# A change to a kernel

A Trainium2 kernel in raw Bass. Each change is traced through the code before it is run; then its result is given, and at the end why.

## The inputs

From the reference program:

~~~python
D_MODEL = 2048
BATCH = 1
SEQ = 128
DEPTH = 1
DEC_BATCH = 1
DEC_SEQ = 512
PAST_LEN = 128
GRID_W = 64
HEAD_DIM = 128
N_DIFF_HEADS = 8
DIFF_QK_DIM = HEAD_DIM // 2
N_GQA_HEADS = 8
N_GQA_KV_HEADS = 2
GQA_GROUP = N_GQA_HEADS // N_GQA_KV_HEADS
MIX_WIDTH = (N_DIFF_HEADS + N_GQA_HEADS) * HEAD_DIM
DIFF_QK_W = N_DIFF_HEADS * 2 * DIFF_QK_DIM
DIFF_V_W = N_DIFF_HEADS * HEAD_DIM
GQA_Q_W = N_GQA_HEADS * HEAD_DIM
GQA_KV_W = N_GQA_KV_HEADS * HEAD_DIM
IN_PROJ_W = 2 * DIFF_QK_W + DIFF_V_W + GQA_Q_W + 2 * GQA_KV_W
N_EXPERTS = 16
CAPACITY_FACTOR = 2
D_EXPERT = D_MODEL // 2
Q_BLOCK = 128
ROPE_THETA = 10000.0
NORM_EPS = 1e-6
N_MOD = 6
kernel_name = "hybrid_diff_gqa_ec_diffusion_step"
~~~

The reference program's inputs, by name, type and shape:

~~~text
x_prompt: float32 [1, 128, 2048]
x_sample: float32 [1, 512, 2048]
c: float32 [1, 2048]
cache_diff_k: float32 [1, 1, 128, 8, 2, 64]
cache_diff_v: float32 [1, 1, 128, 8, 128]
cache_gqa_k: float32 [1, 1, 128, 2, 128]
cache_gqa_v: float32 [1, 1, 128, 2, 128]
c_ctx: float32 [2048]
norm1_g: float32 [1, 2048]
norm2_g: float32 [1, 2048]
w_mod: float32 [1, 2048, 12288]
b_mod: float32 [1, 12288]
w_in: float32 [1, 2048, 4608]
w_out: float32 [1, 2048, 2048]
diff_lambda_q1: float32 [1, 64]
diff_lambda_k1: float32 [1, 64]
diff_lambda_q2: float32 [1, 64]
diff_lambda_k2: float32 [1, 64]
diff_subln_g: float32 [1, 128]
gqa_q_norm_g: float32 [1, 128]
gqa_k_norm_g: float32 [1, 128]
w_router: float32 [1, 2048, 16]
w_expert_gate: float32 [1, 16, 2048, 1024]
w_expert_up: float32 [1, 16, 2048, 1024]
w_expert_down: float32 [1, 16, 1024, 2048]
final_norm_g: float32 [2048]
~~~

## The kernel

This version passes the check below. Parts that the changes do not touch are left out, as marked.

~~~python
import math
from contextlib import ExitStack
import numpy as np
import concourse.bass as bass
from concourse import mybir
from concourse.alu_op_type import AluOpType as ALU
F32 = mybir.dt.float32
F32R = mybir.dt.float32r
BF16 = mybir.dt.bfloat16
U32 = mybir.dt.uint32
ACT = mybir.ActivationFunctionType
AX = mybir.AxisListType.X
P = 128
D = 2048
KC = D // P
LAT, CTX = 512, 128
TOK = LAT + CTX
NT = TOK // P
TL = LAT // P
PAST = 128
NB = 512
HD = 128
DH, GH, KVH = 8, 8, 2
HEADS = DH + GH
GRP = GH // KVH
PROJ = 4608
VW = DH * HD + KVH * HD
NE = 16
DE = 1024
CL, CX = 2 * LAT // NE, 2 * CTX // NE
CAP = CL + CX
EPS = 1e-6
LAM_INIT = 0.8 - 0.6 * math.exp(-0.3 * 0)
GRID_W = 64
DQ = HD // 2
SLOT = 2048
HALF = 1024
RING_A, RING_B, RING_M, RING_O = 4, 2, 2, 4
PLACES = 8
HI_B = 3
HI_D = 3
RING_E = 12
RING_U = RING_E // 2
# ... lines 44 to 50 stand in the diff
KEY_BLOCKS = (8, 2, 3)
HALVES = 8 * len(ORDER)
PARTS = [(0, 2), (2, 4), (6, 4), (10, 4), (14, 2)]
PART_CHUNKS = [2 * size for _, size in PARTS]
PART_AT = [sum(PART_CHUNKS[:i]) for i in range(len(PARTS) + 1)]
GROUPS = ["A0", "A1", "A2", "A3", "A4", 2, 3, 4]
N_MODA = 2 * KC
assert PART_AT[-1] == N_MODA
N_MAC = 2 * KC
N_PAIRED = N_MODA + N_MAC
MACS_AT = [(), tuple(range(2, 16, 2)), tuple(range(0, 16, 2)), (0, 4, 6, 8, 10, 12, 14, 15),
           (*range(0, 16, 2), 15)] + [()] * 4
N_HALF = 2 * KC
HALVES_AT = [()] * 5 + [tuple(range(1, 16)), tuple(range(16)), (2,), ()]
HALF_FILLS = [len(range(i, N_HALF, 3)) for i in range(3)]
assert sum(map(len, MACS_AT)) == N_MAC and sum(map(len, HALVES_AT)) == N_HALF
LATE_AT = {1: 3, 2: 3, 3: 3, 4: 3, 5: 3, 6: 1, 7: 2, 8: 2, 9: 3, 10: 3, 11: 3, 12: 3,
           13: 3, 14: 3, 15: 2, 16: 2, 17: 3, 18: 3, 19: 3, 20: 3, 21: 3, 22: 3, 23: 2, 24: 2}
# ... lines 69 to 98 left out
    at, after = {}, []
# ... lines 100 to 197 left out
    order = [("mod", n) for n in range(4)] + [("proj", 0)]
# ... lines 199 to 205 left out
    n = 0
    for s in XP:
        if s == step:
            return n
        n += 1
XP_TOTAL = len(XP)
ROPED = [(b, t) for b in ROWS_BLOCKS for t in range(NT) if b >= 6 or t < TL]
def proj_count(b, t):
    return ORDER.index(b) * NT + t + 1
def build(nc, a, laid, outs):
    (x_prompt, x_sample, cvec, cache_dk, cache_dv, cache_gk, cache_gv, c_ctx, norm1_g, norm2_g, w_mod, b_mod,
     lq1, lk1, lq2, lk2, subln_g, qn_g, kn_g, w_router, final_g) = a
    y_prompt, y_sample, new_dk, new_dv, new_gk, new_gv = outs
    rope, w_mod_q, w_in_b, w_out_b, w_expert = laid
    ctx = ExitStack()
    with ctx:
        def sb(name, shape, dt=F32):
            return ctx.enter_context(nc.sbuf_tensor(name, shape, dt))
# ... lines 224 to 230 stand in the diff
        H0 = 0
        L0 = H0 + KC * TOK
        Q0 = L0 + KC * TOK
        K0 = Q0 + HEADS * TOK
        R0 = K0 + (DH + KVH) * (TOK + PAST)
        W0 = R0 + RING_B * SLOT
        B0 = W0 + HI_B * HALF
        END = B0 + 6016
        M0 = Q0 + DH * TOK
        def rounded_views(stage, runs):
            views, at_word = {}, 0
            with ExitStack() as laid:
                for name, offset, count, words in sorted(runs, key=lambda r: r[1]):
                    if offset > at_word:
                        laid.enter_context(nc.sbuf_tensor(f"{stage}_below_{name}", [P, offset - at_word], F32R))
                    views[name] = [laid.enter_context(nc.sbuf_tensor(f"{stage}_{name}{i}", [P, words], F32R))
                                   for i in range(count)]
                    at_word = offset + count * words
            return views
        OUT_AT = [R0, R0 + SLOT, K0 + HI_D * HALF, K0 + HI_D * HALF + SLOT]
        E_LAST = W0 + 7040
        UNIT_AT = [R0 + NB, L0 + SLOT, L0 + 3 * SLOT, K0, K0 + 2 * SLOT, L0 - SLOT]
        E_AT = [u + SLOT * i for u in UNIT_AT for i in range(2)]
        assert len(E_AT) == RING_E and E_LAST + SLOT == END and K0 + 4 * SLOT == R0 + NB and R0 + NB + 2 * SLOT == W0 + NB
        parts_B = rounded_views("B", [("x_hi", H0, KC, TOK), ("x_lo", L0, KC, TOK), ("w_lo", R0, RING_B, SLOT),
                                      ("w_hi", W0, HI_B, HALF)])
        parts_D = rounded_views("D", [("oT_hi", H0, HEADS, TOK), ("oT_lo", L0, HEADS, TOK), ("w_hi", K0, HI_D, HALF),
                                      ("w_lo2", OUT_AT[2], 1, SLOT), ("w_lo3", OUT_AT[3], 1, SLOT),
                                      ("w_lo0", OUT_AT[0], 1, SLOT), ("w_lo1", OUT_AT[1], 1, SLOT)])
        arena = sb("arena", [P, END])
        def at(off, *dims):
            v = arena[:, off:off + int(np.prod(dims))]
            if len(dims) == 2:
                v = v.rearrange("p (a b) -> p a b", a=dims[0])
            elif len(dims) == 3:
                v = v.rearrange("p (a b c) -> p a b c", a=dims[0], b=dims[1])
            elif len(dims) == 4:
                v = v.rearrange("p (a b c d) -> p a b c d", a=dims[0], b=dims[1], c=dims[2])
            return v
        xrows = at(Q0, NT, D)
        xT = at(L0, KC, TOK)
        junkA = at(W0, D)
        vrows = at(H0 + RING_A * SLOT, P)[0:32, :]
        brows = at(H0 + RING_A * SLOT + 128, P)[0:96, :]
        lamv = at(K0 + (DH + KVH - 1) * (TOK + PAST), 2, 2, DQ)
        prows = at(H0 + RING_A * SLOT + 256, 2 * P)[0:24, :]
        cdk_rows = at(H0 + RING_A * SLOT + 512, DH * HD)
        cgk_rows = at(H0 + RING_A * SLOT + 1536, KVH * HD)
        grows = at(H0 + RING_A * SLOT + 1792, P)[0:33, :]
        x_full = at(B0 + 4096, TOK)
# ... lines 281 to 283 left out
        assert 2 * D <= DH * TOK
        qT = at(Q0, HEADS, TOK)
        kT = at(K0, DH + KVH, TOK + PAST)
        V = at(H0, NT + 1, VW)
        assert (NT + 1) * VW == 12 * TOK
# ... lines 289 to 296 left out
        E = at(W0, 2, 2, TOK)
        PT = at(W0 + 2560, 2, TOK)
        orows = [at(W0 + 3840, HEADS, HD), at(H0 + 12 * TOK, HEADS, HD),
                 at(W0 + 6912, HEADS, HD)]
        assert 12 * TOK + HEADS * HD <= KC * TOK and W0 + 6912 + HEADS * HD <= END
        osq = at(W0 + 5888, DH * HD)
        oT = at(L0, HEADS, TOK)
        x1 = at(Q0, NT, D)
        G1 = at(W0, 2, D)
        gtmp = at(W0 + 4096, NB)
        LATE_BUF = [E_LAST, E_LAST + NB, K0 + HI_D * HALF + 2 * SLOT]
        assert LATE_BUF[2] + NB <= R0
        late_acc = at(E_LAST + 2 * NB, 2, NB)
        g2rows = at(E_LAST, P)
        logits_T = at(E_LAST + P, 3 * P)
        junkD = at(W0 + 4608, NB // 2).bitcast(BF16)
        wr = at(W0 + 4864, KC, NE)
        wrm = at(W0 + 5120, KC, 2, NE)
        logit = at(W0 + 5632, NT, NE)
        aff = at(W0 + 5712, NT, NE)
        tail_T = [at(W0 + 6304, NB)] + [at(W0 + 2048 + NB * i, NB) for i in range(3)] + [at(H0 + 6928, NB)]
        r_rows = at(W0 + 1280, NT, P)
        x1_cols = bass.AP(tensor=arena[:, :].tensor, offset=arena[:, Q0:END].offset,
                          ap=[[END, P], [1, (NT - 1) * D + P], [P, KC]])
        by_kind = at(W0 + 6816 + P, 3, NE)
# ... lines 322 to 328 stand in the diff
        xL = at(H0 + 3344, KC, CL)
        xC = at(H0 + 4368, KC, CXP)
        sg = [at(W0 + NB, NB), at(W0 + 2 * NB, NB), at(W0 + 6400, NB)]
        hid = [at(W0 + 3 * NB, DE // 4), at(W0 + 3 * NB + DE // 4, DE // 4), at(W0 + 6144, DE // 4)]
        assert W0 + 6400 + NB <= E_LAST
        FIRST = [(0, 2, 3), (2, 4, 7), (6, 6, 4), (12, 4, 5)]
        CTX_AHEAD = 6
        hT = [at(H0 + 6928 + DE // 4 * g, 8, 32) for g in range(3)]
        row_of, tile_of, off_of = [at(H0 + 7696 + NE * i, NE)[0:CAP, :] for i in range(3)]
        offs = at(H0 + 7744, CAP)[0:NE, :].bitcast(U32)
        xrow_out = at(H0 + 4880, D)
        ctx_rows = at(H0 + 4880, 3 * NB)
        assert 4880 + D <= 6928 and L0 - SLOT == H0 + 8192
        G2 = at(W0 + 2048, D)
        fgB = at(E_LAST, D)
        junkF = at(E_AT[1], D)
        finals = [x1[:, t, :] for t in range(NT)]
        ident = sb("ident", [P, P])
        vecT = sb("vecT", [P, 65])
        sublnT = sb("sublnT", [P, 1])
        bmodT = sb("bmodT", [P, 96])
        cT = sb("cT", [P, KC, 32])
        ctmp = sb("ctmp", [P, 32])
        pick = sb("pick", [P, 64])
        modT = sb("modT", [P, 6, 2, KC])
        A1 = sb("A1", [P, 2, KC])
        A2 = sb("A2", [P, 2, KC])
        lams = sb("lams", [P, 2])
        lame = sb("lame", [P, 2])
        neglam = sb("neglam", [P, 1])
        mhalf = sb("mhalf", [P, 8])
        ssx = sb("ssx", [P, NT])
        rstd = sb("rstd", [P, NT])
        ssg = sb("ssg", [P, NT, 4])
        rg = sb("rg", [P, NT, 4])
        mx = sb("mx", [P, 2])
        nmax = sb("nmax", [P, 4, 2])
        ssum = sb("ssum", [P, 4, 2])
        rsum = sb("rsum", [P, 4, 2])
        coef = sb("coef", [P, 1])
        sso = sb("sso", [P, 2, DH])
        ro = sb("ro", [P, 2, DH])
# ... lines 371 to 377 stand in the diff
        lmax = sb("lmax", [P, NT])
        affT = at(E_LAST + NB, LAT // 2)[0:4 * NE, :]
        vals = at(W0 + LAT, CL)[0:4 * NE, :]
        idx = at(W0 + LAT + CL, CL)[0:4 * NE, :].bitcast(U32)
        idxf = at(W0 + LAT + 2 * CL, CL)[0:4 * NE, :]
        slots = at(W0 + LAT + 3 * CL, 2, 2, NE)[0:CL]
        later = at(W0 + LAT + 4 * CL, NE)[0:CL, :]
        moved = at(W0 + LAT + 4 * CL + NE, NE)[0:CL, :]
        flip = at(W0 + LAT + 5 * CL, CL)[0:CL, :]
        aff32 = at(W0 + 1024, TL, 2 * NE)
        assert LAT + 6 * CL <= 1024 and 2 * NE <= CL and 4 * NE == CL
        gateC = sb("gateC", [CAP, NE])
        idxC = sb("idxC", [CAP, NE + 1], U32)
        gcol = sb("gcol", [CAP, 1])
        tok_id = sb("tok_id", [P, 1])
        ssf = sb("ssf", [P, NT])
        ssr, rrow = ms2[0:CAP, 0:2], ms2[0:CAP, 2:3]
        rf = sb("rf", [P, NT])
        ps = ctx.enter_context(nc.psum_tensor("ps", [P, 8 * 512], F32))
        def bank(i, n=1):
            return ps[:, 512 * i:512 * (i + n)]
# ... lines 399 to 413 left out
        g2_stored = sem("g2_stored")
# ... lines 415 to 434 left out
        flip_ready = sem("flip_ready")
# ... lines 436 to 448 left out
        bias_in = sem("bias_in")
# ... lines 450 to 474 left out
        ot_taken = sem("ot_taken")
        out_done = sem("out_done")
        out_taken = sem("out_taken")
        x1_done = sem("x1_done")
        x1_squared = sem("x1_squared")
        rt_done = sem("rt_done")
        rt_taken = sem("rt_taken")
        logits_done = sem("logits_done")
        router_w = sem("router_w")
        wr_in = sem("wr_in")
        cst_done = sem("cst_done")
        cst_taken = sem("cst_taken")
        ms2_ready = sem("ms2_ready")
        rstd2_ready = sem("rstd2_ready")
        route_ready = sem("route_ready")
        lexp_done = sem("lexp_done")
        route_turned = sem("route_turned")
        cols_ready = sem("cols_ready")
# ... lines 493 to 499 stand in the diff
        spread_ready = sem("spread_ready")
        ctx_in = sem("ctx_in")
        xC_ready = sem("xC_ready")
        t1_done = sem("t1_done")
        t1_scaled = sem("t1_scaled")
        xsT_ready = sem("xsT_ready")
        xC_zero = sem("xC_zero")
        lat_done = sem("lat_done")
        sig_done = sem("sig_done")
        hid_ready = sem("hid_ready")
        hT_ready = sem("hT_ready")
        con_out = sem("con_out")
        con_taken = sem("con_taken")
        half_taken = sem("half_taken")
        row_free = sem("row_free")
        y_taken = sem("y_taken")
        gcol_ready = sem("gcol_ready")
        rows_ready = sem("rows_ready")
# ... lines 518 to 536 left out
        def quarter_views(n):
            place = n if n < PLACES else 8 + n % PLACES
            if place in (4, 5, 13, 14):
                half = place - 4 if place < 8 else place - 13
                return at(K0, DH + KVH, TOK + PAST)[:, 4 * half:4 * (half + 1), 0:NB]
# ... lines 542 to 545 left out
            return at(H0 + place * SLOT if place < 4 else Q0 + (place - 8) * SLOT, 4, NB)
# ... lines 547 to 590 left out
        def unit(u):
            t, j = SEQ[u]
            nc_, keys = (2 if j < DH else 1), (LAT + PAST if t < TL else 4 * CTX)
            kh = j if j < DH else DH + (j - DH) // GRP
            scale = (DQ if j < DH else HD) ** -0.5
            return t, j, nc_, keys, kh, scale
# ... lines 597 to 627 left out
        def S_both(u, keys):
            at0 = S_STEP - LAT - P if u == 0 else 0
# ... lines 630 to 635 left out
        def _(sp):
# ... lines 637 to 672 left out
            for cols, src in ((slice(DH * HD, VW), gv_d), (slice(0, NB), dv_d)):
                sp.dma_start(V[:, 0:TL, cols], src[0:LAT, :].rearrange("(t p) c -> p t c", p=P)).then_inc(v_in, 16)
                sp.dma_start(V[:, NT, cols], src[LAT:TOK, :]).then_inc(v_in, 16)
# ... lines 676 to 688 left out
            for c, us in ((13, (0,)), (14, (1,)), (15, (2, 3, 4, 5))):
                after_out(sp, 2 * c + 1)
                if c == 15:
                    sp.wait_ge(early_stored, 96)
                    sp.dma_start(ctx_rows, x1_d[LAT:TOK, 0:3 * NB]).then_inc(ctx_in, 16)
# ... lines 694 to 721 left out
        def _(pe):
# ... lines 723 to 726 left out
            def four_scored(u):
                _, _, comps, _, _, _ = unit(u)
                qs, ks = slice(P * TL, P * NT), slice(LAT + PAST, LAT + PAST + CTX)
# ... lines 730 to 735 left out
            def scores(u):
# ... lines 737 to 744 left out
                if comps == 1:
                    parts = [(0, 0, LAT), (0, LAT, keys)]
                else:
                    parts = [(0, LAT, keys), (1, LAT, keys), (0, 0, 384), (1, P, LAT), (0, 384, LAT), (1, 0, P)]
# ... lines 749 to 758 left out
            for step in STEPS:
# ... lines 760 to 765 left out
                elif kind == "cvec":
                    pe.wait_ge(c_in, 32)
                    b = xp_bank(transposes_before(step))
                    pe.transpose(b[:, 0:32], vrows[:, :], ident[0:32, 0:32]).then_inc(xp_done, 1)
                elif kind == "vectors":
                    pe.wait_ge(small_in, 16 * N_SMALL)
                    b = xp_bank(transposes_before(step))
                    pe.transpose(b[:, 0:33], grows[:, :], ident[0:33, 0:33]).then_inc(xp_done, 1)
                elif kind == "bmod":
                    b = xp_bank(transposes_before(step))
                    pe.transpose(b[:, 0:96], brows[:, :], ident[0:96, 0:96]).then_inc(xp_done, 1)
                elif kind == "paired":
                    b = xp_bank(transposes_before(step))
                    for r in range(2):
                        mm = pe.transpose(b[:, 24 * r:24 * (r + 1)], by_pairs(prows)[:, 0, r, :], ident[0:24, 0:24])
                    mm.then_inc(xp_done, 1)
                elif kind == "cache":
# ... lines 783 to 785 left out
                    for h in range(4 if step[1] < 2 else 2):
                        src = cdk_rows[:, HD * (4 * step[1] + h):HD * (4 * step[1] + h + 1)] if step[1] < 2 \
                            else cgk_rows[:, HD * h:HD * (h + 1)]
                        mm = pe.transpose(b[:, HD * h:HD * (h + 1)], src, ident[:, :])
                    mm.then_inc(xp_done, 1)
                elif kind == "cols":
                    pe.wait_ge(mod_copied, step[1] + 1)
                    b = xp_bank(transposes_before(step))
                    for g in range(PARTS[step[1]][1] if step[1] < len(PARTS) else 4):
                        cols = mstage[:, P * g:P * (g + 1)] if step[1] < len(PARTS) else by_pairs(mstage)[:, g // 2, g % 2, :]
                        mm = pe.transpose(b[:, P * g:P * (g + 1)], cols, ident[:, :])
                    mm.then_inc(xp_done, 1)
                elif kind == "x":
# ... lines 799 to 801 left out
                    for j in range(4):
                        k = 4 * g + j
                        mm = pe.transpose(b[:, P * j:P * (j + 1)], xrows[:, t, P * k:P * (k + 1)], ident[:, :])
# ... lines 805 to 871 left out
                elif kind == "rows":
# ... lines 873 to 878 left out
                    for h in range(2 if blk == 8 else 4):
                        mm = pe.transpose(b[:, HD * h:HD * (h + 1)], prow[:, t, HD * h:HD * (h + 1)], ident[:, :])
                    mm.then_inc(xp_done, 1)
            def prob_transposes(u):
# ... lines 883 to 888 left out
                for b in range(min(4, keys // P)):
                    mm = pe.transpose(four_ps[:, P * b:P * (b + 1)], E[:, u % 2, 0, P * b:P * (b + 1)], ident[:, :])
                if keys > 4 * P:
# ... lines 892 to 894 left out
                    mm = pe.transpose(fifth_ps[:, 0:P], E[:, u % 2, 0, 4 * P:5 * P], ident[:, :])
# ... lines 896 to 915 left out
            def out_transposes(t, r, b):
# ... lines 917 to 921 left out
                for h in range(4):
                    mm = pe.transpose(b[:, HD * h:HD * (h + 1)], orow_of(t)[:, 4 * r + h, :], ident[:, :])
# ... lines 924 to 946 left out
            def raw_transposes(n, t):
# ... lines 948 to 952 left out
                for c in range(4):
                    mm = pe.transpose(bank(5 + i % 2)[:, P * c:P * (c + 1)], rows[:, c // 2, c % 2, :], ident[:, :])
# ... lines 955 to 1033 left out
            for t in range(TL):
                half = slice(2 * NE * (t // 2), 2 * NE * (t // 2 + 1))
                mm = pe.matmul(bank(1)[half, P * (t % 2):P * (t % 2 + 1)], aff32[:, t, :], ident[:, :], start=True, stop=True,
                               skip_group_check=True)
            mm.then_inc(route_turned, 1)
            pe.wait_ge(rstd2_ready, 2)
            pe.wait_ge(rt_taken, 4 * NT)
            for t in range(NT):
                to = bank(6)[:, P * t:P * (t + 1)] if t < TL else bank(3)[:, 2 * P:3 * P]
                mm = pe.matmul(to, r_rows[:, t, :], ident[:, :], start=True, stop=True, skip_group_check=True)
            mm.then_inc(route_turned, 1)
            low, high, ctx = (ident[0:4 * NE, NE * g:NE * (g + 1)] for g in (0, 2, 1))
            for _ in range(14):
                pe.matmul(bank(0)[:, 0:P], ident[:, :], ident[:, :], start=True, stop=True, skip_group_check=True)
            pe.wait_ge(route_ready, 3)
            pe.matmul(bank(5)[:, 0:CX], ctx[:, 0:1].broadcast_to([4 * NE, P]), idxf[:, 0:CX], start=True, stop=True,
                      skip_group_check=True).then_inc(route_turned, 1)
# ... lines 1051 to 1053 left out
            pe.matmul(bank(7)[0:CX, 4 * P - 3 * NE:4 * P - 2 * NE], idxf[:, 0:CX], ctx, start=True, stop=True,
                      skip_group_check=True).then_inc(route_turned, 1)
            for _ in range(6):
                pe.matmul(bank(0)[:, 0:P], ident[:, :], ident[:, :], start=True, stop=True, skip_group_check=True)
# ... lines 1058 to 1064 left out
            def latent_lists():
# ... lines 1066 to 1070 left out
                mm.then_inc(route_turned, 1)
                pe.wait_ge(route_ready, 6)
                pe.wait_ge(flip_ready, 1)
                pe.matmul(bank(4)[0:CL, 0:2 * NE], flip, slots[:, 1].rearrange("p n e -> p (n e)"), start=True, stop=True,
                          skip_group_check=True).then_inc(route_turned, 1)
            def column_places():
                pe.wait_ge(cols_ready, 2)
                pe.wait_ge(cols_ready, 3)
                pe.matmul(bank(7)[0:NE, 3 * P:3 * P + CAP], off_of[:, :], ident[0:CAP, 0:CAP], start=True, stop=True,
                          skip_group_check=True).then_inc(route_turned, 1)
            xs_cols = by_pairs(xs[0:CL, 0:D])
            def gathered_transposes(only):
                for g, (k0, n, b) in enumerate(FIRST):
                    if g not in only:
                        continue
                    pe.wait_ge(gathered, 16)
                    pe.wait_ge(spread_ready, 1)
                    for k in range(k0, k0 + n):
                        mm = pe.matmul(bank(b)[:, CL * (k - k0):CL * (k - k0 + 1)], xs_cols[:, k // 2, k % 2, :],
                                       spread[0:CL, :], start=True, stop=True, skip_group_check=True)
# ... lines 1091 to 1184 left out
        def _(act):
            was_taken(act, 0)
            act.activation(ctmp[:, :], vecT[:, 0:32], ACT.Exp, scale=-1.0).then_inc(silu_exp, 1)
# ... lines 1188 to 1190 left out
            def block_out(b):
# ... lines 1192 to 1195 left out
                for t in range(NT):
                    act.wait_ge(proj_done, NT * o + t + 1)
                    if b == 5:
                        act.activation(V[:, t if t < TL else NT, NB:2 * NB], bank(t), ACT.Copy).then_inc(proj_taken, 1)
# ... lines 1200 to 1206 left out
                    act.activation(prow[:, t, :], bank(t), ACT.Copy).then_inc(proj_taken, 1)
# ... lines 1208 to 1213 left out
            def exps(u):
                t, j, comps, keys, _, scale = unit(u)
# ... lines 1216 to 1218 left out
                if is_four(u):
                    act.activation(four_probs(u), four_probs(u), ACT.Exp, scale=scale).then_inc(exp_done, 1)
                    return
                for c in range(comps):
                    ins = act.activation(E[:, u % 2, c, 0:keys], S_ps(u, c, keys), ACT.Exp,
                                         bias=nmax[:, u % 4, c:c + 1], scale=scale,
                                         accum_out=ssum[:, u % 4, c:c + 1])
                ins.then_inc(exp_done, 1)
            for step in STEPS:
# ... lines 1228 to 1240 left out
                elif kind == "x" and step[2] % 2 == 0:
# ... lines 1242 to 1244 left out
                    act.activation(xT[:, 4 * g:4 * g + 4, P * t:P * (t + 1)], b.rearrange("p (k t) -> p k t", k=4), ACT.Copy)\
                        .then_inc(xp_taken[i % 2], 1)
                elif kind == "modcopy":
# ... lines 1248 to 1254 left out
                    act.activation(mstage[:, 0:n], bank(5)[:, 0:n], ACT.Copy).then_inc(mod_copied, 1)
                elif kind == "split":
# ... lines 1257 to 1261 left out
                    act.activation(w_hi, raw, ACT.Copy).then_inc(w_hi_ready, 1)
                elif kind == "xsplit":
# ... lines 1264 to 1266 left out
                    for v, cols in ((0, slice(0, LAT)), (1, slice(LAT, TOK))):
                        ins = act.activation(parts_B["x_hi"][k][:, cols], xT[:, k, cols], ACT.Identity,
                                             bias=modT[:, 0, v, k:k + 1], scale=A1[:, v, k:k + 1])
# ... lines 1270 to 1272 left out
                elif kind == "rows":
# ... lines 1274 to 1285 left out
                    else:
                        col = P * t if t < TL else LAT + PAST
                        dst = kT[:, 4 * (blk - 2):4 * (blk - 1), col:col + P] if blk < 4 else kT[:, DH:DH + KVH, col:col + P]
                    h = dst.shape[1]
                    act.activation(dst, b[:, 0:h * HD].rearrange("p (h t) -> p h t", h=h), ACT.Copy)\
                        .then_inc(xp_taken[i % 2], 1)
                elif kind == "cache":
# ... lines 1293 to 1295 left out
                    act.activation(kT[:, h0:h0 + n, LAT:LAT + PAST], b[:, 0:n * HD].rearrange("p (h t) -> p h t", h=n),
                                   ACT.Copy).then_inc(xp_taken[i % 2], 1)
            def take_ot(i, b):
# ... lines 1299 to 1303 left out
                if r < 2:
                    act.activation(dst, src, ACT.Copy, scale=sublnT[:, 0:1]).then_inc(ot_taken, 1)
                else:
                    act.activation(dst, src, ACT.Copy).then_inc(ot_taken, 1)
            def take_diff(u):
# ... lines 1309 to 1311 left out
                if is_four(u):
                    inverse = four_stats(u)[2]
                    for i in range(4):
                        ins = act.activation(orow_of(t)[:, j + i, :], O_four[:, i, :], ACT.Copy, scale=inverse[:, i:i + 1])
                    ins.then_inc(diff_taken, 1)
                else:
                    act.activation(orow_of(t)[:, j, :], O_ps, ACT.Copy, scale=rsum[:, u % 4, 0:1]).then_inc(diff_taken, 1)
            def high_out(i):
# ... lines 1320 to 1324 left out
                act.activation(w_hi, raw, ACT.Copy).then_inc(wo_hi, 1)
            def high_head(e):
                act.activation(oT_hi[e][:, :], oT[:, e, :], ACT.Copy).then_inc(o_hi, 1)
            for u in range(UNITS):
# ... lines 1329 to 1338 left out
                ins = act.activation(PT[:, u % 2, 0:min(keys, LAT)], four_ps[:, 0:min(keys, LAT)], ACT.Copy)
                if keys > LAT:
                    ins = act.activation(PT[:, u % 2, LAT:keys], fifth_ps[:, 0:keys - LAT], ACT.Copy)
# ... lines 1342 to 1374 left out
            def take_raw(i):
# ... lines 1376 to 1380 left out
                act.activation(turned_piece(n, t), bank(5 + i % 2), ACT.Copy).then_inc(rt_taken, 1)
            def store_rows(n):
                cols = slice(NB * n, NB * (n + 1))
                for dst in (x1_d, acc_d):
                    act.dma_start(dst[:, cols].rearrange("(t p) n -> p t n", p=P), x1[:, :, cols]).then_inc(early_stored, 16)
            for i in range(HI_D, 32 + HI_D - 1):
                if i < 32:
                    high_out(i)
                n, h = (i - HI_D) // 8, (i - HI_D) % 8
                if n > 0 and h == 0:
                    act.wait_ge(x1_done, NT * n)
                    store_rows(n - 1)
                    squares(n - 1, range(NT))
                if n > 0:
                    for t in RAW_AT.get(h, ()):
                        take_raw(NT * (n - 1) + t)
            for t in range(NT):
                squares(3, (t,))
                take_raw(3 * NT + t)
            act.wait_ge(route_ready, 1)
            act.activation(aff[:, :, :], logit[:, :, :], ACT.Exp).then_inc(lexp_done, 1)
            act.wait_ge(t1_done, 1)
            act.wait_ge(xC_zero, 1)
# ... lines 1404 to 1415 stand in the diff
            act.sem_inc(y_taken, 1)
            def final_squares(t):
                act.wait_ge(x_in[t], 48)
                if t > 0:
                    act.wait_ge(f_squared, t)
                act.activation(junkF, finals[t], ACT.Square, accum_out=ssf[:, t:t + 1]).then_inc(f_squared, 1)
            for e in range(NE):
                for g in range(3):
                    if g < 2:
                        act.wait_ge(lat_done, 2 * e + g + 1)
                    else:
                        act.wait_ge(xused, e * XCH + 16)
                    act.activation(sg[g][0:64, :], bank(g)[64:128, :], ACT.Silu).then_inc(sig_done, 1)
                if e > 0:
                    act.wait_ge(scattered, 16 * e)
                if e == NE - 1:
                    for t in range(NT):
                        final_squares(t)
                act.wait_ge(con_out, e + 1)
                for n in range(2):
                    act.activation(xrow_out[CL:CAP, NB * n:NB * (n + 1)], bank(6)[CXP * n:CXP * n + CX, :], ACT.Copy)
                act.wait_ge(xused, e * XCH + 24)
                act.activation(xrow_out[0:CL, 0:2 * NB], bank(4, 2)[0:CL, :], ACT.Copy).then_inc(half_taken, 1)
                act.activation(xrow_out[0:CL, 2 * NB:4 * NB], bank(4, 2)[CL:2 * CL, :], ACT.Copy).then_inc(y_taken, 1)
# ... lines 1440 to 1445 left out
        def _(pool):
            def rows16(v):
                return v.rearrange("o (k p) -> (o k) p", p=P)
            pool.memset(ident[:, :], 0.0).then_inc(ident_half, 1)
            pool.wait_ge(ident_half, 1)
            pool.affine_select(out=ident[:, :], in_=ident[:, :], compare_op=ALU.not_equal, fill=1.0, base=0,
                               pattern=[[-1, P]], channel_multiplier=1).then_inc(ident_ready, 1)
            pool.memset(mhalf[:, :], -0.5).then_inc(const_ready, 1)
            pool.iota(tok_id[:, :], [[0, 1]], base=P, channel_multiplier=1, allow_small_or_imprecise_dtypes=True)\
# ... lines 1455 to 1544 left out
                    .then_inc(piece_landed[j % 3], 16)
            pool.wait_ge(scored, UNITS)
            late = 0
            for n in range(3):
                upto = 3 + sum(c for i, c in LATE_AT.items() if i < 8 * (n + 1))
                while late < min(upto, 4 * KC):
                    late_load(late)
                    late += 1
            pool.wait_ge(g2_ready, 1)
            pool.wait_ge(bias_in, 64)
            for c in range(4):
                pool.dma_start(mod_d[1].rearrange("v (q c j) -> c (v q) j", q=4, c=4)[c], g2rows[32 * c:32 * c + 8, :],
                               accum_op=ALU.add).then_inc(g2_stored, 16)
            for t in range(NT):
                cols = slice(NB * 3, D)
                pool.wait_ge(x1_done, NT * 3 + t + 1)
                for dst, stored in ((x1_d, raw_stored), (acc_d, acc_stored)):
                    pool.dma_start(dst[P * t:P * (t + 1), cols], x1[:, t, cols]).then_inc(stored, 16)
            pool.wait_ge(ms2_ready, 1)
# ... lines 1564 to 1581 stand in the diff
                                    bass.IndirectOffsetOnAxis(ap=idxC[0:CL, 0:1], axis=0)).then_inc(gathered, 16)
            pool.wait_ge(acc_stored, N_STORED)
            pool.wait_ge(rt_taken, 4 * NT)
            pool.wait_ge(x1_squared, 4 * NT)
            pool.wait_ge(t1_done, 1)
            for t in range(NT):
                pool.tensor_copy(x1[:, t, 3 * NB:D], tail_T[t]).then_inc(x_placed, 1)
            for e in range(NE - 1):
                pool.wait_ge(rows_ready, e + 1)
                pool.indirect_dma_start(acc_d[:, :], bass.IndirectOffsetOnAxis(ap=idxC[:, e:e + 1], axis=0),
                                        xrow_out[0:CAP, :], None, compute_op=ALU.add).then_inc(scattered, 16)
                pool.wait_ge(scattered, 16 * (e + 1))
                pool.sem_inc(row_free, 1)
            pool.wait_ge(t1_done, len(FIRST) + 1)
            pool.indirect_dma_start(xs[0:CAP, 0:D], None, acc_d[:, :],
                                    bass.IndirectOffsetOnAxis(ap=idxC[:, NE - 1:NE], axis=0)).then_inc(gathered, 16)
            for t in range(NT):
                pool.wait_ge(fms_ready, t + 1)
# ... lines 1600 to 1610 left out
        def _(dve):
            steps = [0]
            def link(ins):
                steps[0] += 1
                ins.then_inc(dve_step, 1)
                dve.wait_ge(dve_step, steps[0])
            def bc(v, n, axis=1):
                shape = list(v.shape)
                shape.insert(axis, n)
                return v.unsqueeze(axis).broadcast_to(shape)
# ... lines 1621 to 1625 left out
            def mean_squares(b):
                W, h = (KVH * HD, KVH) if b == 8 else (NB, NB // HD)
                for t in range(NT):
# ... lines 1629 to 1633 left out
                    ins = dve.tensor_reduce(ssg[:, t, 0:h], rz[:, 0:W].rearrange("p (h d) -> p h d", h=h), AX, ALU.add)
                    link(ins)
                dve.tensor_scalar(ssg[:, :, 0:h], ssg[:, :, 0:h], 1.0 / HD, EPS, ALU.mult, ALU.add).then_inc(rowms_ready, 1)
            def shape_rows(b, t):
# ... lines 1638 to 1643 left out
                if b >= 6:
# ... lines 1645 to 1648 left out
                    link(dve.tensor_tensor(v3, v3, bc(rg[:, t, 0:h], HD, 2), ALU.mult))
                    if t == TL:
                        dve.tensor_tensor(v3, v3, bc(gains[:, 1 if b == 8 else 0, :], h), ALU.mult).then_inc(roped, 1)
# ... lines 1652 to 1659 left out
                dve.tensor_tensor(y3, vv, bc(tab[:, 0, :], grp), ALU.mult)
                for hf in range(2):
# ... lines 1662 to 1664 left out
                    ins = dve.tensor_tensor(half(rz[:, 0:W], hf), half(v, 1 - hf), bc(s, grp), ALU.mult)
                link(ins)
                dve.tensor_tensor(v, ry[:, 0:W], rz[:, 0:W], ALU.add).then_inc(roped, 1)
            def fold_gains():
                dve.wait_ge(rope_in, 128)
                dve.wait_ge(xp_done, transposes_before(("x", NT - 1, 3)) + 1)
                for tab, g in ((ropeK, 1), (ropeQ, 0)):
                    gn = gains[:, g, :]
                    link(dve.tensor_tensor(tab[:, :, 0, :], ropeQ[:, :, 0, :], bc(gn, TL), ALU.mult))
# ... lines 1674 to 1711 left out
            def maxima(u):
                t, j, comps, keys, _, scale = unit(u)
# ... lines 1714 to 1716 left out
                if is_four(u):
                    link(dve.tensor_reduce(four_stats(u)[0], four_scores(u), AX, ALU.max))
                    return
                S = S_both(u, keys) if comps == 2 else S_ps(u, 0, keys).rearrange("p (c k) -> p c k", c=1)
                link(dve.tensor_reduce(mx[:, 0:comps], S, AX, ALU.max))
                dve.tensor_scalar(nmax[:, u % 4, 0:comps], mx[:, 0:comps], -scale, None, ALU.mult).then_inc(max_done, 1)
            def four_shifted(u):
                dve.wait_ge(pt_done, u - 1)
                dve.tensor_tensor(four_probs(u), four_scores(u), bc(four_stats(u)[0], CTX, 2), ALU.subtract)\
                    .then_inc(max_done, 1)
            def four_combine(u):
# ... lines 1728 to 1731 left out
                link(dve.tensor_reduce(total, probs, AX, ALU.add))
# ... lines 1733 to 1738 left out
                link(dve.tensor_tensor(probs[:, 4:8, :], probs[:, 4:8, :], bc(factor, CTX, 2), ALU.mult))
# ... lines 1740 to 1756 left out
            for step in STEPS:
# ... lines 1758 to 1808 left out
                elif kind == "lam":
                    link(dve.tensor_tensor(lamv[:, 0], lamv[:, 0], lamv[:, 1], ALU.mult))
                    dve.tensor_reduce(lams[:, :], lamv[:, 0], AX, ALU.add).then_inc(lam_sum, 1)
# ... lines 1812 to 1814 left out
                elif kind == "cols":
# ... lines 1816 to 1821 left out
                    if mi < len(PARTS):
# ... lines 1823 to 1825 left out
                        for m in (1, 0):
                            ins = dve.tensor_tensor(modT[:, m, :, ks], halves[2 - 2 * m],
                                                    bc(bmodT[:, KC * m + k0:KC * m + k0 + size], 2), ALU.add)
# ... lines 1829 to 1833 left out
                        dve.scalar_tensor_tensor(out=A1[:, :, ks], in0=modT[:, 1, :, ks], scalar=1.0,
                                                 in1=bc(vecT[:, 32 + k0:32 + k0 + size], 2), op0=ALU.add, op1=ALU.mult)\
# ... lines 1836 to 1847 left out
                    if m == 4:
                        was_taken(dve, i)
                        link(dve.scalar_tensor_tensor(out=A2[:, :, :], in0=modT[:, m], scalar=1.0,
                                                      in1=bc(vecT[:, 48:64], 2),
# ... lines 1852 to 1857 left out
                elif kind == "xsplit":
# ... lines 1859 to 1863 left out
                    for v, cols in ((0, slice(0, LAT)), (1, slice(LAT, TOK))):
# ... lines 1865 to 1875 left out
            def take_gqa(u):
# ... lines 1877 to 1879 left out
                if is_four(u):
                    dve.tensor_tensor(orow_of(t)[:, j:j + 4, :], O_four, bc(four_stats(u)[2], HD, 2), ALU.mult)\
# ... lines 1882 to 1884 left out
            def head_squares(t, r):
# ... lines 1886 to 1890 left out
                link(dve.tensor_reduce(sso[:, v, hs], o3, AX, ALU.add))
                dve.tensor_scalar(sso[:, v, hs], sso[:, v, hs], 1.0 / HD, EPS, ALU.mult, ALU.add).then_inc(oms_ready, 1)
            def head_norms(t, r):
# ... lines 1894 to 1896 left out
                dve.tensor_tensor(od, od, bc(ro[:, t // TL, hs], HD, 2), ALU.mult).then_inc(onorm_ready, 1)
# ... lines 1898 to 1959 left out
            for i in range(32):
# ... lines 1961 to 1967 left out
                if i == 30:
                    link(dve.memset(aff32[:, :, :], -1.0))
                    for m, (a0, v) in enumerate(((0, 0), (2 * NE * 2, 0), (0, 1))):
                        sel = ident[:, a0:a0 + 4 * NE].rearrange("p (c v e) -> p v e c", c=2, v=2)[:, v]
                        ins = dve.tensor_reduce(by_kind[:, m, :], sel, AX, ALU.add)
# ... lines 1973 to 1978 left out
                if i == 1:
                    dve.wait_ge(wr_in, 16)
                    for v in range(2):
                        dve.tensor_tensor(wrm[:, :, v, :], wr[:, :, :], bc(A2[:, v, :], NE, 2), ALU.mult).then_inc(router_w, 1)
                if i == 3:
                    dve.wait_ge(cst_done, 1)
                    dve.memset(ones[:, :], 1.0)
                    for v in range(2):
                        ins = dve.tensor_scalar(cst2[:, NE * v:NE * (v + 1)], bank(5)[0:2, 0:NE], ident[0:2, v:v + 1], None,
                                                ALU.mult)
                    ins.then_inc(cst_taken, 1)
                if i == 6:
                    dve.wait_ge(cst_done, 2)
                    dve.tensor_copy(cstB[:, :, :], bank(6)[:, 0:2 * NE].rearrange("p (v e) -> p v e", v=2)).then_inc(cst_taken, 1)
                for _ in range(LATE_AT.get(i, 0)):
                    late_piece(late)
                    late += 1
            dve.wait_ge(out_done, 4 * NT)
            dve.memset(xC[:, :, :], 0.0).then_inc(xC_zero, 1)
            dve.wait_ge(x1_squared, 4 * NT)
            link(dve.tensor_reduce(ms2[:, :], ss2[:, :, :], AX, ALU.add))
            dve.tensor_scalar(ms2[:, :], ms2[:, :], 1.0 / D, EPS, ALU.mult, ALU.add).then_inc(ms2_ready, 1)
            dve.wait_ge(logits_done, 4 * NT)
# ... lines 2002 to 2008 stand in the diff
                                               scalar=rstd2[:, t:t + 1], in1=cstB[:, 0 if t < TL else 1, :],
                                               op0=ALU.mult, op1=ALU.add)
            link(ins)
            link(dve.tensor_reduce(lmax[:, :], logit[:, :, :], AX, ALU.max))
            dve.tensor_tensor(logit[:, :, :], logit[:, :, :], bc(lmax[:, :], NE, 2), ALU.subtract).then_inc(route_ready, 1)
            dve.wait_ge(lexp_done, 1)
            link(dve.tensor_reduce(lmax[:, :], aff[:, :, :], AX, ALU.add))
            link(dve.reciprocal(lmax[:, :], lmax[:, :]))
            for t, kind in ((slice(0, TL), slice(0, NE)), (slice(TL, NT), slice(NE, 2 * NE))):
                to = aff32[:, :, kind] if kind.start == 0 else aff32[:, 1:2, kind]
                ins = dve.tensor_tensor(to, aff[:, t, :], bc(lmax[:, t], NE, 2), ALU.mult)
            ins.then_inc(route_ready, 1)
            dve.wait_ge(route_turned, 1)
            row = bank(1)[0:4 * NE, 0:LAT // 2]
            for r in range(CL // 8):
                top = slice(8 * r, 8 * r + 8)
                link(dve.max(vals[:, top], row))
                link(dve.max_index(idx[:, top], vals[:, top], row))
                if r == CX // 8 - 1:
                    dve.tensor_copy(idxf[:, 0:CX], idx[:, 0:CX]).then_inc(route_ready, 1)
                if r == CX // 8:
                    dve.wait_ge(route_turned, 3)
                    dve.wait_ge(const_ready, 2)
                    dve.tensor_scalar(picked, bank(5)[:, 0:CX], tok_id[:, 0:1], rstd2[:, TL:TL + 1], ALU.is_equal, ALU.mult)\
# ... lines 2033 to 2037 left out
            dve.wait_ge(route_turned, 5)
            dve.tensor_copy(slots.rearrange("p h n e -> p (h n e)"), bank(3)[0:CL, 0:4 * NE]).then_inc(route_ready, 1)
            dve.wait_ge(route_ready, 6)
            dve.wait_ge(route_turned, 6)
            turned = bank(4)[0:CL, 0:2 * NE]
            dve.scalar_tensor_tensor(out=later, in0=turned[:, 0:NE], scalar=float(LAT // 2), in1=slots[:, 0, 0, :],
                                     op0=ALU.add, op1=ALU.subtract)
            link(dve.tensor_tensor(moved, turned[:, NE:2 * NE], slots[:, 0, 1, :], ALU.is_gt))
            link(dve.tensor_tensor(later, later, moved, ALU.mult))
            link(dve.tensor_tensor(later, later, slots[:, 0, 0, :], ALU.add))
            dve.tensor_copy(idxC[0:CL, 0:NE], later).then_inc(cols_ready, 1)
            ctx_lists = bank(7)[:, 4 * P - 3 * NE:4 * P]
            dve.tensor_scalar(idxC[CL:CAP, 0:NE], ctx_lists[CL:CAP, NE:2 * NE], float(LAT - P), None, ALU.add)
            dve.tensor_copy(gateC[CL:CAP, :], ctx_lists[CL:CAP, 2 * NE:3 * NE])
            dve.tensor_scalar(idxC[0:CX, NE:NE + 1], ctx_lists[0:CX, NE - 1:NE], -float(P), None, ALU.add)
            dve.tensor_tensor(gateC[0:CL, :], turned[:, NE:2 * NE], slots[:, 0, 1, :], ALU.max).then_inc(cols_ready, 1)
            dve.wait_ge(cols_ready, 2)
            dve.wait_ge(out_done, 4 * NT)
            link(dve.tensor_copy(row_of[:, :], idxC[:, 0:NE]))
            link(dve.tensor_scalar(tile_of[:, :], row_of[:, :], float(P), None, ALU.is_ge))
            for t in range(2, NT):
                link(dve.scalar_tensor_tensor(out=tile_of[:, :], in0=row_of[:, :], scalar=float(P * t), in1=tile_of[:, :],
# ... lines 2060 to 2065 stand in the diff
            kinds = ((0, lat), (1, con))
            def scaled(k0, n, b):
                src = bank(b)[:, 0:n * CL].rearrange("p (k c) -> p k c", k=n)
                return dve.tensor_tensor(xstage[:, k0:k0 + n, lat], src, bc(A2[:, 0, k0:k0 + n], CL, 2), ALU.mult)
            def shifted_latents(ks):
                return dve.tensor_tensor(xL[:, ks, :], xstage[:, ks, lat], bc(modT[:, 3, 0, ks], CL, 2), ALU.add)
            def shifted(ks):
                shifted_latents(ks)
                return dve.tensor_tensor(xC[:, ks, 0:CX], xstage[:, ks, con], bc(modT[:, 3, 1, ks], CX, 2), ALU.add)
            def expert_hidden(e):
                for g in range(3):
                    dve.wait_ge(sig_done, e * 3 + (g + 1))
                    for c in range(2):
                        cs = slice(DE // 4 * c, DE // 4 * (c + 1))
                        ins = dve.tensor_tensor(hid[g][64 * c:64 * (c + 1), :], bank(g)[0:64, cs], sg[g][0:64, cs], ALU.mult)
                    ins.then_inc(hid_ready, 1)
                    dve.wait_ge(hid_ready, e * 3 + (g + 1))
                    dve.transpose(hT[g].rearrange("p b i -> p (b i)"), hid[g]).then_inc(hT_ready, 1)
                dve.tensor_copy(gcol[:, :], gateC[:, bass.ds(e, 1)]).then_inc(gcol_ready, 1)
            def next_rows(e):
                dve.wait_ge(x_gathered, e + 1)
                for v, cs in kinds:
                    ins = dve.tensor_tensor(xstage[:, :, cs], xstage[:, :, cs], bc(A2[:, v, :], cs.stop - cs.start, 2), ALU.mult)
# ... lines 2089 to 2132 left out
            dve.wait_ge(route_turned, 2)
            for t in (TL, *range(TL)):
                x_k = x1[:, t, :].rearrange("p (k c) -> p k c", k=KC)
                r_t = bank(6)[:, P * t:P * (t + 1)] if t < TL else bank(3)[:, 2 * P:3 * P]
                dve.tensor_tensor(x_k, x_k, bc(r_t, KC), ALU.mult).then_inc(x_normed, 1)
# ... lines 2138 to 2165 left out
            dve.wait_ge(gathered, 32)
            for h, taken, at_least in ((0, half_taken, NE), (1, y_taken, NE + 1)):
# ... lines 2168 to 2171 left out
                dve.tensor_tensor(xrow_out[0:CAP, cs], xrow_out[0:CAP, cs], xs[0:CAP, cs], ALU.add).then_inc(rows_ready, 1)
# ... lines 2173 to 2182 left out
def rope_tables():
    t = np.arange(LAT)
    row, col = (t // GRID_W).astype(np.float32), (t % GRID_W).astype(np.float32)
    cols = []
    for dim in (DQ, HD):
# ... lines 2188 to 2192 left out
        cols += [np.cos(both).reshape(LAT, dim), (np.sin(both) * sign).reshape(LAT, dim)]
# ... lines 2194 to 2214 left out
_OUTS = [(1, CTX, D), (1, LAT, D), (1, 1, CTX, DH, 2, DQ), (1, 1, CTX, DH, HD), (1, 1, CTX, KVH, HD),
         (1, 1, CTX, KVH, HD)]
def kernel(**inputs):
# ... lines 2218 to 2221 left out
    for name in _INS:
        v = np.ascontiguousarray(inputs[name])
        arrays[f"in_{name}"] = v
        args.append(nc.dram_tensor(f"in_{name}", v.shape, F32, kind="ExternalInput").ap())
    laid = []
    for name, v in (("rope", rope_tables()),
# ... lines 2228 to 2232 left out
        laid.append(nc.dram_tensor(f"in_{name}", v.shape, F32, kind="ExternalInput").ap())
    outs = [nc.dram_tensor(f"out_{i}", s, F32, kind="ExternalOutput").ap() for i, s in enumerate(_OUTS)]
# ... lines 2235 to 2237 left out
~~~

## The check

Each version is built for the chip and then run in the instruction-level simulator with its race detector on. The run must end, and the outputs must be finite and agree with the reference within bounds. A version can fail by a data race, a semaphore race, a deadlock, NaN or inf, wrong values, a read of memory that it has not written, or a refusal by the build. The simulator fills memory that was never written with NaN and refuses most reads of bytes that still belong to an earlier tile. The race detector takes semaphore waits and drains, with what follows from them, as order. Queue order serves between TensorE's matmuls and transposes, except in the row-tile case below; on another engine it does not order a compute instruction's write after an earlier compute instruction's read, whatever the distance. It also counts as data races, when nothing orders them, two engines on one PSUM bank and 32-partition quadrant, reads included; two matmuls from different row tiles of one tiling mode into one bank and quadrant; and two Pool instructions in which different Q7 cores both read or both write the same 16 partitions, the cores being counted from each operand's start partition. A wait on an engine's compute instruction covers its earlier compute instructions. Most reads of SBUF or PSUM bytes last written under another tensor's name are refused, padding included.

## Change 1, to the kernel above

~~~diff
--- before.py
+++ after.py
@@ -44,7 +44,6 @@
 LAST_SUMS = {8: (0,), 9: (1,), 10: (2,), 11: (3,)}
 XCH = 24
 CXP = 32
-ROW_PAD = 16
 ORDER = [8, 2, 3, 4, 0, 1, 6, 7, 5]
 ROWS_BLOCKS = [b for b in ORDER if b not in (4, 5)]
 NORM_BLOCKS = [b for b in ORDER if b >= 6]
@@ -224,7 +223,7 @@
         def sem(name):
             return ctx.enter_context(nc.semaphore(name))
         acc_d = nc.dram_tensor("acc_d", [TOK, D], F32, kind="Internal").ap()
-        x1_d = nc.dram_tensor("x1_d", [TOK, D + ROW_PAD], F32, kind="Internal").ap()
+        x1_d = nc.dram_tensor("x1_d", [TOK, D], F32, kind="Internal").ap()
         gv_d = nc.dram_tensor("gv_d", [TOK, KVH * HD], F32, kind="Internal").ap()
         dv_d = nc.dram_tensor("dv_d", [TOK, NB], F32, kind="Internal").ap()
         mod_d = nc.dram_tensor("mod_d", [2, 2, D], F32, kind="Internal").ap()
@@ -322,7 +321,8 @@
         assert W0 + 6816 + P + 3 * NE <= E_LAST
         assert 6304 + NB <= 6816 and 2048 + 3 * NB <= 4096 and 1280 + NT * P <= 2048
         oT_hi, oT_lo = [parts_D["oT_hi"][i] for i in HI_AT], parts_D["oT_lo"]
-        xs = at(H0, D + ROW_PAD)
+        xs = at(H0, D)
+        tok_row = at(W0 + 4608, LAT)[0:CL, :]
         spread = at(W0 + 4096, CL)
         picked = at(W0 + 4096 + CL, CX)
         xstage = at(H0 + 2064, KC, CAP)
@@ -371,7 +371,7 @@
         ss2 = sb("ss2", [P, NT, 4])
         ms2 = sb("ms2", [P, NT])
         rstd2 = sb("rstd2", [P, NT])
-        rstdP = sb("rstdP", [P, NT, ROW_PAD])
+        r_picked = sb("r_picked", [CL, 1])
         cst2 = sb("cst2", [2, 2 * NE])
         ones = at(W0 + 6816, P)[0:2]
         cstB = sb("cstB", [P, 2, NE])
@@ -493,7 +493,6 @@
         acc_stored = sem("acc_stored")
         raw_stored = sem("raw_stored")
         early_stored = sem("early_stored")
-        r_stored = sem("r_stored")
         fg_in = sem("fg_in")
         g2_in = sem("g2_in")
         gathered = sem("gathered")
@@ -1404,12 +1403,11 @@
             for k in range(KC):
                 act.activation(xC[:, k, 0:CX], bank(0)[:, CX * k:CX * (k + 1)], ACT.Identity, bias=modT[:, 3, 1, k:k + 1],
                                scale=A2[:, 1, k:k + 1]).then_inc(xC_ready, 1)
-            act.wait_ge(gathered, 16)
-            act.activation(spread[0:CL, :], ident[0:CL, 0:CL], ACT.Copy, scale=xs[0:CL, D:D + 1]).then_inc(spread_ready, 1)
-            act.wait_ge(cols_ready, 2)
+            act.wait_ge(cols_ready, 4)
+            act.activation(spread[0:CL, :], ident[0:CL, 0:CL], ACT.Copy, scale=r_picked[:, 0:1]).then_inc(spread_ready, 1)
             act.wait_ge(route_turned, 2)
+            act.wait_ge(g2_stored, 64)
             act.dma_start(fgB, final_g.partition_broadcast(P)).then_inc(fg_in, 16)
-            act.wait_ge(g2_stored, 64)
             act.wait_ge(x_placed, NT)
             act.dma_start(G2[0:CL, :], mod_d[1, 0].partition_broadcast(CL)).then_inc(g2_in, 16)
             act.dma_start(G2[CL:CAP, :], mod_d[1, 1].partition_broadcast(CX)).then_inc(g2_in, 16)
@@ -1564,18 +1562,16 @@
             power(rstd2[:, :], ms2[:, :], NT, rstd2_ready)
             pool.wait_ge(rstd2_ready, 1)
             pool.tensor_copy(r_rows, rstd2[:, :].unsqueeze(2).broadcast_to([P, NT, P])).then_inc(rstd2_ready, 1)
-            pool.wait_ge(ms2_ready, 2)
-            for t in range(NT):
-                pool.dma_start(x1_d[P * t:P * (t + 1), D:D + ROW_PAD], rstdP[:, t, :]).then_inc(r_stored, 16)
             pool.wait_ge(route_ready, 2)
             pool.memset(flip, 0.0).then_inc(ident_half, 1)
             pool.wait_ge(ident_half, 2)
             pool.affine_select(out=flip, in_=flip, compare_op=ALU.not_equal, fill=1.0, base=1 - CL,
                                pattern=[[1, CL]], channel_multiplier=1).then_inc(flip_ready, 1)
+            pool.iota(tok_row, [[1, LAT]], base=0, channel_multiplier=0, allow_small_or_imprecise_dtypes=True)\
+                .then_inc(flip_ready, 1)
             pool.wait_ge(out_done, 4 * NT)
             pool.wait_ge(raw_stored, N_STORED)
             pool.wait_ge(early_stored, 96)
-            pool.wait_ge(r_stored, 16 * NT)
             pool.wait_ge(cols_ready, 1)
             pool.sem_inc(row_free, 1)
             pool.indirect_dma_start(xs[0:CL, :], None, x1_d[:, :],
@@ -2002,7 +1998,6 @@
             dve.tensor_copy(logits_T[:, 0:2 * P], bank(7)[:, 0:2 * P])
             dve.tensor_copy(logits_T[0:64, 2 * P:3 * P], bank(7)[0:64, 2 * P:3 * P]).then_inc(cst_taken, 1)
             dve.wait_ge(rstd2_ready, 1)
-            dve.tensor_copy(rstdP[:, :, :], bc(rstd2[:, :], ROW_PAD, 2)).then_inc(ms2_ready, 1)
             dve.wait_ge(cst_done, 3)
             for t in range(NT):
                 ins = dve.scalar_tensor_tensor(out=logit[:, t, :], in0=bank(0)[:, NE * t:NE * (t + 1)],
@@ -2060,6 +2055,11 @@
                                               op0=ALU.is_ge, op1=ALU.add))
             dve.scalar_tensor_tensor(out=off_of[:, :], in0=tile_of[:, :], scalar=float(D - P), in1=row_of[:, :],
                                      op0=ALU.mult, op1=ALU.add).then_inc(cols_ready, 1)
+            dve.wait_ge(route_turned, 2)
+            dve.wait_ge(flip_ready, 2)
+            link(dve.scalar_tensor_tensor(out=tok_row, in0=tok_row, scalar=row_of[0:CL, 0:1], in1=bank(6)[0:CL, 0:LAT],
+                                          op0=ALU.is_equal, op1=ALU.mult))
+            dve.tensor_reduce(r_picked[:, :], tok_row, AX, ALU.add).then_inc(cols_ready, 1)
             dve.wait_ge(route_turned, 7)
             dve.tensor_copy(offs[:, :], bank(7)[0:NE, 3 * P:3 * P + CAP]).then_inc(route_ready, 1)
             lat, con = slice(0, CL), slice(CL, CAP)
~~~

### Trace

1. The hunks, in order.
 - ROW_PAD is removed.
 - `x1_d` becomes [TOK, D].
 - `xs` shrinks to D words, and `tok_row = at(W0 + 4608, LAT)[0:CL, :]` is new.
 - `rstdP` [P, NT, 16] is replaced by `r_picked` [CL, 1].
 - Semaphore `r_stored` is removed.
 - ACT: the `gathered` 16 wait is dropped, the `cols_ready` wait goes from 2 to 4 and moves ahead of the `spread` write, whose scale is now `r_picked`. The `g2_stored` wait moves above the `fgB` DMA.
 - Pool: the `ms2_ready` 2 wait, the five pad DMAs and the `r_stored` wait go. An iota into `tok_row` incrementing `flip_ready` is added.
 - DVE: the `rstdP` copy with its `ms2_ready` increment goes.
 - DVE: after `off_of` come waits on `route_turned` 2 and `flip_ready` 2, a `scalar_tensor_tensor` reading bank 6, and a `tensor_reduce` that increments `cols_ready`.

2. Values. Is bank 6 the row of rstd values by token? PE writes `matmul(bank(6)[:, P * t:P * (t + 1)], r_rows[:, t, :], ident)`, which is lhsT.T @ rhs. Element [m, n] is the sum over k of r_rows[k, t, m] * ident[k, n], which is rstd2[n, t], the same for every m. For t = 0 columns 0..127 hold tile 0, for t = 2 columns 256..383 hold tile 2, for t = 3 columns 384..511 hold tile 3. Column c is therefore the rstd of latent token c. The iota pattern [[1, 512]] with channel multiplier 0 gives 0..511 on each of 64 partitions. `row_of[0:CL, 0:1]` is `idxC[:, 0]`, expert 0's latent rows, the same index that the gather uses through `idxC[0:CL, 0:1]`. Integers up to 511 are exact in fp32. One column matches, all others give zero, and the sum is that rstd exactly. The old value at `xs[.., D]` was the same number.

3. Placement of `tok_row`. It covers W0+4608..5119 on partitions 0..63. That overlaps `junkD` (4608..4863) and `wr` (4864..5119); `wrm` starts at 5120 and `picked` ends at 4192. Can the iota land while `junkD` is being written or `wr` read? Pool waits `route_ready` 2. The second DVE increment follows `dve.wait_ge(x1_squared, 4 * NT)`, so ACT's squares are finished. It also follows `cst_done` 3 and the `wrm` products that read `wr`. `logits_done` 4*NT was waited as well. Both old uses are closed by that chain. The array bytes are under the name `arena`, and iota writes all 512 columns before DVE reads them.

4. Later users of those words. `G2` ends at W0+4096, `sg` and `hid` occupy 512..2047 and 6144..6911, `tail_T` 2048.. and 6304..6815, the expert ring ends at W0+512, and the last slot begins at W0+7040. None of these printed names touches 4608..5119.

5. Pool neighbours. The affine_select on `flip` and the iota have disjoint outputs, and both start at partition 0 with 64 partitions, so each Q7 core handles the same partitions in both. No core reads another's data. `flip_ready` becomes 1 then 2 from one engine; PE waits for 1, DVE for 2. Could PE's wait be met by the iota instead? Covering the Pool instruction covers its earlier ones, and 1 is reached first by the affine_select.

6. DVE read of bank 6. Does any engine write or read bank 6 at that moment? PE's r matmuls increment `route_turned` to 2, which DVE waits for. ACT's last reads of bank 6 were `take_raw`, and PE waited `rt_taken` 4*NT before those matmuls. Later the unchanged loop reads `bank(6)` again for `x_normed`, on the same DVE queue after the new read, so all four tiles must stay intact until then. `FIRST` uses banks 3, 7, 4 and 5. The expert outputs to bank 6 belong to code after that; the lines guarding them are left out, but the later read needs at least the same protection.

7. Operand legality. The instruction has in0 in SBUF, in1 in PSUM, one fp32 pointer scalar and an fp32 SBUF output. The Trainium skill's PSUM page permits a Vector instruction one PSUM tensor input, and pointer scalars do not count. In-place use of `tok_row` is element for element. `row_of` was linked when written. The result is linked before `tensor_reduce` reads it, so the same-engine read-after-write has its wait. `r_picked` is [64, 1], the reduction of [64, 512] along X.

8. `cols_ready`. The increments are 1 after `idxC`, 2 after `gateC`, 3 after `off_of`, 4 after `r_picked`, all from DVE. Pool waits 1, PE 2 and 3, ACT now 4. PE's wait of 3 still follows `off_of`. ACT at 4 reads `r_picked` after its writer. Cycle? DVE needs `route_turned` 2, which PE raises before any gathered work, and `flip_ready` 2, which Pool raises before its gather, having needed only `route_ready` 2. DVE had passed that long before. `route_turned` 7 needs `cols_ready` 3, already given. No circle forms.

9. The dropped `gathered` 16 on ACT. `spread` at W0+4096..4159 has old `gtmp` data; DVE work in that phase precedes `cols_ready`. PE waits both `gathered` 16 and `spread_ready` itself before using `xs` and `spread`. What about `fgB` at E_LAST..+2047, now possibly issued before the gather? It covers `g2rows`, `logits_T`, `affT`, the late buffers and `late_acc`. The Pool DMAs that read `g2rows` are closed by `g2_stored` 64, now ahead of `fgB`. `logits_T` was consumed before DVE passed `cst_done` 3, provided the left-out transposes signal it; late pieces precede on DVE, so `cols_ready` 4 covers them. `G2` still waits `x_placed`, hence the reads of `tail_T`.

10. Removed store path. `x1_d` now has exactly D columns; `early_stored` 96 covers columns 0..1535 and `raw_stored` covers 1536..2047, so the gather of whole rows reads only written bytes. `xs[0:CL, :]` is 64 by 2048, matching. The lost `ms2_ready` increment had only the removed wait in the printed lines; Pool keeps its wait of 1. Space shrinks by 320 bytes and gains a tiny tile.

11. Weighing. Values are preserved, counts match and no cycle appears. The riskiest new access is the iota over `junkD` and `wr`; it is closed by `pool.wait_ge(route_ready, 2)` resting on DVE's `x1_squared` wait. Next is the earlier `fgB` store, closed by `act.wait_ge(g2_stored, 64)` and `cols_ready` 4. The forecast is a pass, with remaining doubt on the left-out users of W0+4608 and bank 6.

Verdict before the run: it passes the check (chance of passing: 87 in 100).

### Result

The version passed the check. It also gave the right result on a Trainium2 chip.

## Why change 1 passed

A near version failed with a data race:

~~~text
RaceCondition: Single-core race (core 0)
WRITE(arena) without proper synchronization with prior op READ(arena) that updates g2_stored to 16, but this WRITE only waited on g2_stored >= 0. Both are SDMA packets (numbered per (queue, engine) ring, over the whole run, in the order their producers registered them): prior is packets on SWDGE queue 0 (qPoolDynamic) engines 0,1,2,3,4,5,6,7 (#158 on engine 0); current is packets on HWDGE queue of Activation (qActDynamicHW) engines 0,1,2,3,4,5,6,7,8,9,10,11,12,13,14,15 (#17 on engine 0): different DMA queues, and nothing but a waited semaphore orders packets across queues. Remedy: wait the ear [cut]
[cut]
~~~

From that version to this one:

~~~diff
--- before.py
+++ after.py
@@ -1407,6 +1407,6 @@
             act.activation(spread[0:CL, :], ident[0:CL, 0:CL], ACT.Copy, scale=r_picked[:, 0:1]).then_inc(spread_ready, 1)
             act.wait_ge(route_turned, 2)
+            act.wait_ge(g2_stored, 64)
             act.dma_start(fgB, final_g.partition_broadcast(P)).then_inc(fg_in, 16)
-            act.wait_ge(g2_stored, 64)
             act.wait_ge(x_placed, NT)
             act.dma_start(G2[0:CL, :], mod_d[1, 0].partition_broadcast(CL)).then_inc(g2_in, 16)
~~~

The place most easily broken is the reuse of the words at `E_LAST`. `g2rows = at(E_LAST, P)` is the source of four accumulating Pool DMAs, each adding 16 to `g2_stored`. `fgB = at(E_LAST, D)` is overwritten by an ACT DMA.

ACT formerly waited `gathered` 16 first. Likely that protected `fgB`, since the gather is issued later on the same Pool DMA path and its full count follows the earlier DMAs. The change drops that wait. `cols_ready` 4 shows at most that Pool issued the `g2rows` DMAs before its iota, because Pool does not wait for `g2_stored` there.

With `act.wait_ge(g2_stored, 64)` above the `fgB` DMA, all four source reads are complete (4 x 16 = 64). The near version left that wait below. Its message names a WRITE of `arena` on the Activation queue against a READ that updates `g2_stored` to 16, with the write having waited only for `g2_stored >= 0`. The message does not name the tensors, but the printed lines do: the only DMAs that add to `g2_stored` read `g2rows`, and the only DMA that the moved line passes is the one that writes `fgB`.

With no drain between, as here, the deciding rule is the one in the message and in the DMA page: only a waited completion semaphore orders packets across queues.

The new `r_picked` value also holds: bank 6 is complete at `route_turned` 2, `tok_row` at `flip_ready` 2, and ACT reads after `cols_ready` 4.

The trace in hindsight. The forecast was right. Step 9 decided it, closing the `g2rows` reads with `g2_stored` 64. Step 9 is false in "the late buffers": `LATE_BUF[2]` lies below `R0`, so `fgB` covers two of the three. Step 3 is false in "`picked` ends at 4192": `picked` has `CX` = 16 words from W0+4160, so it ends at W0+4175, still clear of `tok_row`. Step 8 is false in "having needed only `route_ready` 2": Pool first waits also for `g2_ready` 1, `bias_in` 64, `x1_done`, `ms2_ready` 1, `rstd2_ready` 1 and `ident_half` 2. None of these needs the new DVE lines, so no cycle follows. Step 9's point on `logits_T` and step 6's on later writers of bank 6 rested on left-out lines; the simulator pass shows no race there. The correct result on a Trainium2 chip is a separate observation.

To carry over. When a change replaces a wait on a late DMA's completion with a wait on a compute result, list what the old wait covered indirectly, above all earlier DMAs still reading a buffer that the next DMA overwrites, and find a completion wait for each.
